# A change to a kernel

A Trainium2 kernel in raw Bass. Each change is traced through the code before it is run; then its result is given, and at the end why.

## The inputs

From the reference program:

~~~python
D_MODEL = 1024
BATCH = 1
SEQ = 256
DEPTH = 2
NORM_EPS = 1e-6
GLA_HEADS = 4
GLA_DV = D_MODEL // 8
GLA_DK = GLA_DV // 2
GLA_LOWRANK = 16
GLA_TAU = 16.0
GLA_CHUNK = 64
NSA_HEADS = 8
NSA_KV_GROUPS = 2
NSA_HEAD_DIM = D_MODEL // 16
CMP_BLOCK = 32
CMP_STRIDE = 16
CMP_HIDDEN = 4 * NSA_HEAD_DIM
SEL_BLOCK = 64
N_SELECT = 8
WINDOW = 512
Q_BLOCK = 128
D_INNER = 2 * D_MODEL
SSM_HEAD_DIM = 64
SSM_HEADS = D_INNER // SSM_HEAD_DIM
SSM_GROUPS = 4
SSM_STATE = 128
CONV_K = 4
SSM_CHUNK = 64
CONV_CH = D_INNER + 2 * SSM_GROUPS * SSM_STATE
FFN_DENSE = ((8 * D_MODEL // 3 + 127) // 128) * 128
N_EXPERTS = 8
TOP_K = 2
FFN_EXPERT = 7 * D_MODEL // 2
N_EVEN = (DEPTH + 1) // 2
N_ODD = DEPTH // 2
HYB_SPLITS = (GLA_HEADS * GLA_DK, GLA_HEADS * GLA_DK, GLA_HEADS * GLA_DV, GLA_LOWRANK, GLA_HEADS * GLA_DV,
              NSA_HEADS * NSA_HEAD_DIM, 6 * NSA_KV_GROUPS * NSA_HEAD_DIM, 3 * NSA_HEADS)
HYB_IN = sum(HYB_SPLITS)
SSM_SPLITS = (D_INNER, CONV_CH, SSM_HEADS)
def setup_inputs(seed=0):
    out = dict(first_inputs(seed))
    for name, value in second_inputs(seed + 1).items():
        if name != "x":
            out[name + "_2"] = value
    return out
def setup_inputs(seed=0):
    import zlib
    import numpy as np
    out = dict(_drawn_inputs(seed))
    spreads = {}
    factors = {'gla_gk_bias': 5.784,
     'gla_out_norm': 2.71,
     'nsa_cmp_pe': 5.432,
     'dense_mod_b': 3.024,
     'ssm_conv_b': 5.208,
     'ssm_d': 3.36,
     'moe_mod_b': 2.785,
     'norm1_g_2': 3.643,
     'ev_conv_b_2': 8.0,
     'ev_ln_g_2': 7.684,
     'ev_ln_b_2': 8.0,
     'ev_lq1_2': 6.696,
     'ev_lk1_2': 8.0,
     'ev_lq2_2': 8.0,
     'ev_lk2_2': 8.0,
     'ev_subln_g_2': 6.443,
     'od_hy_short_b_2': 8.0,
     'od_hy_b1_2': 8.0,
     'od_hy_freq1_2': 8.0,
     'od_hy_b2_2': 8.0,
     'od_hy_freq2_2': 8.0,
     'od_dn_alog_f_2': 8.0,
     'od_dn_dtb_f_2': 6.907,
     'od_dn_dtb_b_2': 3.666,
     'od_dn_norm_g_2': 8.0}
    for name, (base, spread) in spreads.items():
        noise = np.random.default_rng([zlib.crc32(name.encode()), seed]).standard_normal(out[name].shape)
        drawn = base * np.exp(spread * noise) if base else spread * noise
        out[name] = jnp.asarray(drawn.astype(out[name].dtype))
    for name, factor in factors.items():
        out[name] = (out[name] * factor).astype(out[name].dtype)
    return out
~~~

## The kernel

This version passes the check below. Parts that the changes do not touch are left out, as marked.

~~~python
from contextlib import ExitStack
import concourse.bass as bass
from concourse import mybir
import numpy as np
F32 = mybir.dt.float32
F32R = mybir.dt.float32r
U32 = mybir.dt.uint32
I32 = mybir.dt.int32
ALU = mybir.AluOpType
ACT = mybir.ActivationFunctionType
AX = mybir.AxisListType
MUL, ADD, SUB, MAX, MIN = ALU.mult, ALU.add, ALU.subtract, ALU.max, ALU.min
# ... lines 13 to 39 left out
    at, n = {}, 0
    for name, k in table:
        at[name] = (n, k)
# ... lines 43 to 57 left out
        self.ap, self.name, self.before = ap, name, before
# ... lines 59 to 99 left out
    def wait_ge(self, *name):
        if not self.c.counting:
            self._wait(*self.c.value[name])
        return self
# ... lines 104 to 108 left out
    def own(self):
        if self.mine is not None:
            self._wait(*self.mine)
        return self.g
    def done(self, *name, empties=None, frees=()):
        sem = name[0].split(".")[0] + "_" + WHO[self.who]
        self.n[sem] = self.n.get(sem, 0) + 1
        self.mine = (sem, self.n[sem])
        if self.c.counting:
            assert len(name) == 1 or name not in self.c.value, name
            assert self.c.signaller.setdefault(name[0], self.who) == self.who, name
            self.c.value[name] = self.mine
            if empties is not None:
                self.c.emptied.setdefault(empties, []).append(self.mine)
            for i in frees:
                self.c.freed.setdefault(i, []).append(self.mine)
        return self.c.sem(sem), 1
# ... lines 126 to 148 left out
        self.at, self.size = 0, size
        self.ap = ctx.enter_context(nc.sbuf_tensor(f"AR{n}", [128, size], F32))
        self.fr = [ctx.enter_context(nc.sbuf_tensor(f"FR{n}_{i}", [128, k], F32R)) for i, k in enumerate(parts)]
    def get(self, size, pat=None, **kw):
        a = self.ap[:, self.at:self.at + size]
        self.at += size
        assert self.at <= self.size, self.at
        return a.rearrange(pat, **kw) if pat else a
# ... lines 157 to 160 left out
MODS = (("hyb_mod", 16, 1), ("hyb_gate", 8, 1), ("dense_mod", 24, 1), ("ssm_mod", 24, 1), ("moe_mod", 24, 1), ("ada0", 48, 2), ("ada1", 48, 2))
# ... lines 162 to 182 left out
        self.at, self.last_up = {}, {}
# ... lines 184 to 203 left out
        names, at, last = [], {}, {}
# ... lines 205 to 308 left out
        self.key, self.count, self.holds = {}, {}, {}
    def add(self, place, key):
        self.key[place] = key
    def take(self, allowed, tag, key):
        place = min(allowed, key=lambda x: (self.key[x], x))
        before = self.holds.get(place)
        self.key[place], self.holds[place] = key, tag
        self.count[place] = self.count.get(place, 0) + 1
        return place, self.count[place], before
def program(nc, W, CS, SM, XIN, OUT):
    with ExitStack() as ctx:
        def sb(name, shape, dt=F32):
            return ctx.enter_context(nc.sbuf_tensor(name, shape, dt))
# ... lines 322 to 331 left out
        with ExitStack() as first:
            HT_low = first.enter_context(nc.sbuf_tensor("HT_low", [128, 8, 512], F32R))
# ... lines 334 to 338 left out
        MN = {n: (sb("M_" + n, [128, nt, c]), sb("N_" + n, [128, 2, 8, c])) for n, nt, c in MODS}
# ... lines 340 to 346 left out
        index = {}
        for i, name in enumerate(order):
            index.setdefault(name, []).append(i)
        def slot(name, n):
            return index[name][n]
# ... lines 352 to 460 left out
        def mod_dve(g, s):
            def step(name, slots, j):
                M, N = MN[name]
# ... lines 464 to 516 left out
        def root_act(g, s, x, at, n, rows):
            s.wait_ge(x + ".sums")
            g.activation(RT[:, at:at + n], counts.bank(x + ".sums")[:, 0:n], ACT.Sqrt, bias=eps, scale=1.0 / rows).then_inc(
                *s.done(x + ".root", empties=(x + ".sums",)))
        def rstd_dve(g, s, x, at, n):
            s.wait_ge(x + ".root")
            g.reciprocal(RT[:, at:at + n], RT[:, at:at + n]).then_inc(*s.done(x + ".rstd"))
        def spread_pe(g, s, x, at, n):
            s.wait_ge(x + ".rstd")
            for t in range(n):
                if t % 4 == 0:
                    b = counts.take(x + ".wide", t // 4)
                    s.wait_emptied(b)
                ins = mm(g, b.ap[:, t % 4 * 128:t % 4 * 128 + 128], [(bc(RT[:, at + t:at + t + 1], (128, 128)), ident)])
                if t % 4 == 3 or t == n - 1:
                    ins.then_inc(*s.done(x + ".wide", t // 4))
# ... lines 533 to 575 left out
        def norm_dve(g, s, x, dst, weight, pair=None, M=None, shift_at=0, halves=(0,), between=None, first=None):
# ... lines 577 to 612 left out
        def down_slot(g, s, x, name, i, n, acc, rhs, ready, load=True, free=True, kks=(0, 1)):
# ... lines 614 to 634 left out
        def down_pe(g, s, x, name, n, rhs, ready, bg=None, load=True, free=True, later=None, steps=None):
            acc = down_begin(x)
# ... lines 637 to 641 left out
        def residual_dve(g, s, x, ready, M, gate_at, c=0):
            for m in range(8):
                s.wait_ge(*(("two", x, m // 2) if m < 6 else ready))
                ps = counts.bank(x, m // 2)[:, (m % 2) * 256:(m % 2) * 256 + 256]
                g.scalar_tensor_tensor(out=XT[:, c, m, :], in0=ps, scalar=M[:, gate_at + m, c:c + 1], in1=XT[:, c, m, :], op0=MUL,
                                       op1=ADD).then_inc(*s.done("res", x, m, empties=(x, m // 2) if m % 2 else None))
        class Splits:
# ... lines 649 to 653 left out
            def pair(self, i):
                return self.hi[:, i % self.parts, :], self.lo[:, i % self.parts, :]
# ... lines 656 to 661 left out
            def make_act(self, g, s, n):
                while self.made < n:
                    i = self.made
                    src, wait, _ = self.get(*self.names[i])
                    wait(s)
                    if i >= self.parts:
                        s.wait_ge(self.x + ".used", i - self.parts)
                    g.activation(self.pair(i)[0], src, ACT.Copy).then_inc(*s.done(self.x + ".hi", i))
                    self.made += 1
# ... lines 671 to 673 left out
            def make_dve(self, g, s, n):
                while self.made < n:
                    i = self.made
                    src, wait, sl = self.get(*self.names[i])
                    hi, lo = self.pair(i)
                    wait(s)
                    if i >= self.parts:
                        s.wait_ge(self.x + ".used", i - self.parts)
                    s.wait_ge(self.x + ".hi", i)
                    g.tensor_tensor(lo, src, hi.bitcast(F32), SUB).then_inc(*s.done(self.x + ".lo", i, frees=sl))
                    self.made += 1
        class InPlace(Splits):
            def __init__(self, x, names, hi, released, get):
                self.x, self.names, self.hi, self.released, self.get = x, names, hi, released, get
                self.made = 0
            def pair(self, i):
                return self.hi(i)[0], ring_low[:, where[slot(*self.names[i])][0], :]
            def make_act(self, g, s, n):
                while self.made < n:
                    i = self.made
                    src, wait, _ = self.get(*self.names[i])
                    wait(s)
                    for one in self.hi(i)[1]:
                        s.wait_ge(*one)
                    g.activation(self.pair(i)[0], src, ACT.Copy).then_inc(*s.done(self.x + ".hi", i))
                    self.made += 1
            def make_dve(self, g, s, n):
                while self.made < n:
                    i = self.made
                    src, wait, _ = self.get(*self.names[i])
                    high, low = self.pair(i)
                    wait(s)
                    s.wait_ge(self.x + ".hi", i)
                    g.tensor_tensor(low, src, high.bitcast(F32), SUB).then_inc(*s.done(self.x + ".lo", i))
                    self.made += 1
        def from_ring(name, n):
# ... lines 710 to 714 left out
        def down3(g, s, x, pair, i, n, acc, hid):
            w = [v.rearrange("p (k c) -> p k c", k=2) for v in pair]
            for kk, m in down_order(i == n - 1):
                h = m % 2
                if i == 0 and kk == 0:
                    s.wait_emptied(acc[m // 2])
                for j, (l, r) in enumerate(three([v[:, kk, m * 128:m * 128 + 128] for v in w], [v[:, kk, :] for v in hid])):
                    ins = g.matmul(acc[m // 2].ap[:, h * 256:h * 256 + 256], l, r,
                                   start=i == 0 and kk == 0 and h == 0 and j == 0,
                                   stop=i == n - 1 and kk == 1 and h == 1 and j == 2, skip_group_check=True)
                if i == n - 1 and kk == 1 and m in (1, 3, 5):
                    ins.then_inc(*s.done("two", x, m // 2))
            return ins
# ... lines 728 to 739 left out
        HY_LOW, HY_CMP, HY_QB, HY_SLC, HY_WIN, HY_K, HY_Q, HY_V, HY_R = 0, 1, 2, 4, 5, 6, 7, 8, 10
        hy = Stage()
        m_ = memory(1, 25900)
        with ExitStack() as first:
            hy.low = first.enter_context(nc.sbuf_tensor("hy_low", [128, 25900], F32R))
# ... lines 745 to 779 left out
        m_.at = mark_
# ... lines 781 to 791 left out
        def hybrid_high(i):
            at = hy.high_at[hy.names[i][1]]
            free = {2: [("hy.in", HY_K)], 3: [("hy.in", HY_V)], 4: [("hy.kte",), ("hy.kd",), ("hy.qd",)]}
# ... lines 795 to 803 left out
        def hybrid_pe(g, s, bg):
# ... lines 805 to 826 left out
            def rows3(u):
                pair, b = begin3(u)
# ... lines 829 to 831 left out
            def tokens3(u):
                pair, b = begin3(u)
# ... lines 834 to 1279 left out
        m_ = memory(2, 2400, (4 * SLOT, 4 * SLOT, 2048, 2048, 1536, 1536))
        de.fr, (de.HH, de.HL) = m_.fr[0:2], m_.fr[2:4]
        de.d = [x[:, :].rearrange("p (r k t) -> p r k t", r=3, k=2) for x in m_.fr[4:6]]
        de.hid = [m_.get(512, "p (k t) -> p k t", k=2) for _ in range(2)]
# ... lines 1284 to 1289 left out
        def dense_pe(g, s, bg):
# ... lines 1291 to 1295 left out
            acc = [counts.take("dn.down", m, keep=True) for m in range(4)]
# ... lines 1297 to 1382 left out
        m_ = memory(3, 25500, (384,))
        with ExitStack() as first:
            ma.low = first.enter_context(nc.sbuf_tensor("ma_low", [128, 25500], F32R))
# ... lines 1386 to 1429 left out
        def mamba_pe(g, s, bg):
# ... lines 1431 to 1559 left out
            acc = down_begin("ma.down")
# ... lines 1561 to 1649 left out
        def mamba_dve(g, s, bg):
# ... lines 1651 to 1699 left out
            def low(q):
                for k in range(4 * q, 4 * q + 4):
                    s.wait_ge("ma.yhi", k)
                    g.tensor_tensor(ma.ylo[:, k, :], ma.y[:, k, :], ma.yhi[:, k, :].bitcast(F32), SUB).then_inc(*s.done("ma.ylo", k))
# ... lines 1704 to 1741 left out
        m_ = memory(4, 25900)
# ... lines 1743 to 1763 left out
        mo.hid = [mo.hid2[i // 2][:, i % 2 * 256:i % 2 * 256 + 256].rearrange("p (k j) -> p k j", k=2) for i in range(4)]
# ... lines 1765 to 1806 left out
        def route_act(g, s):
# ... lines 1808 to 1810 left out
            for x in range(2):
                for n in range(2):
                    s.wait_ge("mo.htm_ps", x, n)
                    g.activation(mo.htm[:, x, n * 512:n * 512 + 512], counts.bank("mo.htm", x, n)[:, :], ACT.Copy).then_inc(
# ... lines 1815 to 1818 left out
        def experts_sel_dve(g, s, p, key, e):
            rows = line_of(p).rows(e)
            for x in range(2):
                if e:
                    s.wait_ge(p + ".gather", e - 1, 1)
                s.own().tensor_scalar(mo.Sel[:, x, 0:rows], cs("iota")[:, 0:rows], key[:, x, e:e + 1], None, ALU.is_equal).then_inc(*s.done(p + ".sel0", e, x))
        def experts_gates_dve(g, s, p, key, gate, e):
            for x in range(2):
                if e:
                    s.wait_ge(p + ".sgt", e - 1)
                s.own().tensor_scalar(mo.SG[:, x, :], cs("iota"), key[:, x, e:e + 1], gate[:, x, e:e + 1], ALU.is_equal, MUL).then_inc(*s.done(p + ".sel", e, x))
        def rank_dve(g, s):
            n = counts.bank("mo.rank")[:, 16:24]
            size, rank, low, over = [mo.hid2[1][:, 8 * i:8 * i + 8] for i in range(4)]
# ... lines 1833 to 1839 left out
            g.tensor_scalar(low, rank, 3.5, 32.0, ALU.is_gt, MUL).then_inc(*s.done("mo.order"))
# ... lines 1841 to 1847 left out
            s.own().tensor_tensor(over, n, low, ADD).then_inc(*s.done("mo.order", empties=("mo.rank",)))
# ... lines 1849 to 1851 left out
            g.scalar_tensor_tensor(out=mo.keys[1], in0=mo.keys[0], scalar=-float(CAP), in1=bc(low.unsqueeze(1), (128, 2, 8)), op0=ADD, op1=ADD).then_inc(
                *s.done("mo.key"))
            s.own().tensor_scalar(mo.keys[2], mo.keys[1], -float(CAP), None, ADD).then_inc(*s.done("mo.key"))
        def route_dve(g, s, bg):
# ... lines 1856 to 1866 left out
            s.own().tensor_tensor(d[:, 0, :], mo.v8[:, :, 1], mo.v8[:, :, 0], SUB).then_inc(*s.done("mo.gap"))
# ... lines 1868 to 1877 left out
            g.tensor_tensor(mo.keys[0], ps[:, 0:16].rearrange("p (t e) -> p t e", t=2), mo.M, MUL).then_inc(*s.done("mo.key"))
            s.own().tensor_scalar(mo.keys[0], mo.keys[0], -1.0, None, ADD).then_inc(*s.done("mo.key"))
# ... lines 1880 to 1893 left out
        def experts_pe(g, s, p, load_flag=None):
            line, acc = line_of(p), {}
# ... lines 1896 to 1909 left out
            def up(b):
# ... lines 1911 to 1915 left out
                for j, h in enumerate(line.halves(b)):
# ... lines 1917 to 1929 left out
                    ins.then_inc(*s.done(p + ".up", b, j, frees=used_up))
# ... lines 1931 to 1936 left out
            def down(n):
# ... lines 1938 to 1955 left out
                ins.then_inc(*s.done(p + ".down", n, frees=(tag,)))
# ... lines 1957 to 1985 left out
        def experts_act(g, s, p, load_flag=None):
            line = line_of(p)
            def prep(e):
                rows = line.rows(e)
                for n in range(2):
# ... lines 1991 to 1993 left out
                    g.activation(mo.hg[e % 2][:, 4 * n:4 * n + 4, 0:rows], counts.bank(p + ".gather", e, n)[:, 0:4 * rows].rearrange("p (k j) -> p k j", k=4),
                                 ACT.Copy).then_inc(*s.done(p + ".g", e, n, empties=(p + ".gather", e, n)))
# ... lines 1996 to 1998 left out
                g.activation(mo.ST[e % 2], counts.bank(p + ".sgt", e)[:, 0:256], ACT.Copy).then_inc(*s.done(p + ".st", e, empties=(p + ".sgt", e)))
# ... lines 2000 to 2004 left out
            def y(e):
# ... lines 2006 to 2010 left out
                ins.then_inc(*s.done(p + ".ya", e, empties=(p + ".acc", e, 0)))
# ... lines 2012 to 2025 left out
        def experts_dve(g, s, p, key, gate, load_flag=None):
# ... lines 2027 to 2041 left out
            def y(e):
# ... lines 2043 to 2045 left out
                if line.groups[e] == 3:
                    for q in range(4):
                        ins = g.tensor_copy(mo.Y[e % 2][group(2 + q // 2), q % 2 * 2:q % 2 * 2 + 2, :], pair2(counts.bank(p + ".acc", e, 1))[group(q), :, :])
                else:
                    for q in (2, 3):
                        ins = g.tensor_copy(mo.Y[e % 2][group(1), q % 2 * 2:q % 2 * 2 + 2, :], pair2(counts.bank(p + ".acc", e, 0))[group(q), :, :])
                ins.then_inc(*s.done(p + ".yd", e, empties=(p + ".acc", e, line.groups[e] - 2)))
            def scatter(e):
                for m in range(8):
# ... lines 2055 to 2059 left out
                    g.scalar_tensor_tensor(out=XT[:, 0, m, :], in0=ps, scalar=MN["moe_mod"][0][:, 16 + m, 0:1], in1=XT[:, 0, m, :], op0=MUL,
                                           op1=ADD).then_inc(*s.done(p + ".res", e, m, empties=(p + ".scat", e, m // 2) if m % 2 else None))
            prep(0)
            if p == "mo":
                norm_dve(g, s, "even", HT, mod_weight("ada0", 0), halves=(1,))
# ... lines 2065 to 2095 left out
        def moe_pe(g, s, bg):
# ... lines 2097 to 2100 left out
            again.passes(lambda p, key: experts_pe(g, s, p))
            counts.back_to(first)
        def moe_act(g, s):
# ... lines 2104 to 2107 left out
            again.passes(lambda p, key: experts_act(g, s, p))
        def moe_dve(g, s, bg):
# ... lines 2110 to 2112 left out
            again.passes(lambda p, key: experts_dve(g, s, p, key, mo.gm))
# ... lines 2114 to 2127 left out
            s.seen = seen
        ev = Stage()
        m_ = memory(5, 25952)
        with ExitStack() as first:
            ev.low = first.enter_context(nc.sbuf_tensor("ev_low", [128, 25952], F32R))
        ev.names = [("ev_in", 3), ("ev_in", 4)]
        ev.hhi, ev.hlo = [ev.low[:, at:at + 4096].rearrange("p (k t) -> p k t", k=8) for at in (14264, 10104)]
        ev.R = m_.get(512)
        ev.U = m_.get(4 * 2 * 286)
        ev.Uv = ev.U.rearrange("p (m s t) -> p m s t", m=4, s=2)
        ev.qT = m_.get(2048, "p (m t) -> p m t", m=4)
        ev.kT = m_.get(2048, "p (m t) -> p m t", m=4)
        ev.vt = m_.get(2048, "p (x c) -> p x c", x=4)
        ev.sgm = [m_.get(512) for _ in range(2)]
        ev.lam = m_.get(8)
        ev.lw = m_.get(128)
        ev.sc = [[m_.get(512) for _ in range(2)] for _ in range(3)]
        ev.PT = [m_.get(512) for _ in range(2)]
        ev.mx = m_.get(32)
        ev.su = m_.get(32)
        m_.at = 25952 - 4096
        ev.C = m_.get(2048, "p (m t) -> p m t", m=4)
        ev.oD = m_.get(2048, "p (m t) -> p m t", m=4)
        ev.sq = ev.U[:, 0:2048]
        ev.of = ev.oD.rearrange("p m t -> p (m t)")
        ev.idx = [(x, h) for x in range(4) for h in range(4)]
        def even_down(s, x):
            return counts.bank("ev.down", x)
        EV_U, EV_G, EV_Q, EV_K, EV_V = (0, 2), (1, 3), (4, 5), (6, 7), (8, 9)
# ... lines 2157 to 2162 stand in the diff
                for h in range(2):
                    ins = proj(g, slot("ev_in", n), h * 128, 128, counts.bank("ev.in", n, h)[:, a:b_], a, b_)
                    if a == 0:
                        ins.then_inc(*s.done("ev.in", n, h, frees=(slot("ev_in", n),) if h else ()))
            def begin(n):
                for h in range(2):
                    s.wait_emptied(counts.take("ev.in", n, h))
                wait_slot(s, slot("ev_in", n))
            w = even_splits()
            def rows3(n):
                for h in range(2):
                    b = counts.take("ev.in", n, h)
                    s.wait_emptied(b).wait_ge("ev.hlo", 0).wait_ge("ev.lo", n - 3)
                    up3(g, w.pair(n - 3), (ev.hhi, ev.hlo), h * 128, b.ap[:, :]).then_inc(
                        *s.done("ev.in", n, h, frees=(slot("ev_in", n),) if h else ()))
            def tokens(n):
                i = slot("ev_in", EV_V[n])
                wait_slot(s, i)
                for x in range(4):
# ... lines 2182 to 2185 left out
                    if x % 2:
                        ins.then_inc(*s.done("ev.v", n, x // 2, frees=(i,) if x == 3 else ()))
            def scores(t):
# ... lines 2189 to 2191 left out
                for m in range(2):
# ... lines 2193 to 2195 left out
                    mm(g, b.ap[:, 0:512 - k0], [(ev.qT[q, h, x * 128:x * 128 + 128], ev.kT[q, h, k0:512])]).then_inc(*s.done("ev.s_ps", t, m))
            def turned(i):
# ... lines 2198 to 2202 left out
                ins.then_inc(*s.done("ev.pt_ps", i))
            def values(i):
# ... lines 2205 to 2210 left out
                mm(g, held[0].ap[:, h * 128:h * 128 + 128], [(ev.vt[:, k0 + k, h * 128:h * 128 + 128], ev.PT[i % 2][:, k * 128:k * 128 + 128])
                                                             for k in range(4 - k0)]).then_inc(*s.done("ev.o_ps", i))
                if h == 3:
                    counts.drop("ev.o", x)
# ... lines 2215 to 2220 stand in the diff
            held, acc = [None], {}
            norm_done(s, "even", (1,))
            for n in range(3):
                begin(n)
# ... lines 2225 to 2245 left out
            for t in ev_steps:
# ... lines 2247 to 2253 left out
                if t == 1:
                    b = counts.take("ev.mean")
                    s.wait_emptied(b).wait_ge("ev.tap", 3, 30)
                    mm(g, b.ap[:, :], [(ones, ev.C[:, m, :]) for m in range(4)]).then_inc(*s.done("ev.mean_ps"))
                if t == 4:
                    b = counts.take("ev.var")
                    s.wait_emptied(b).wait_ge("ev.sq")
                    mm(g, b.ap[:, :], [(ones, ev.sq[:, m * 512:m * 512 + 512]) for m in range(4)]).then_inc(*s.done("ev.var_ps"))
            tiles_sums(0)
# ... lines 2263 to 2278 stand in the diff
                for h in range(2):
                    s.wait_ge("ev.in", EV_G[p], h)
                    if p:
                        s.wait_ge("ev.glu", h)
                    g.activation(ev.sgm[h].rearrange("p (s t) -> p s t", s=2), counts.bank("ev.in", EV_G[p], h)[:, :].rearrange("p (s t) -> p s t", s=2),
                                 ACT.Sigmoid).then_inc(*s.done("ev.gate", 2 * p + h, empties=("ev.in", EV_G[p], h)))
            def exps(t):
                x, h = ev.idx[t]
                n = 512 if x < 2 else 256
                if t >= 3:
                    s.wait_ge("ev.pt_ps", t - 3)
# ... lines 2290 to 2293 left out
            def turned(i):
                n = 512 if ev.idx[i][0] < 2 else 256
                s.wait_ge("ev.pt_ps", i)
                if i >= 2:
                    s.wait_ge("ev.o_ps", i - 2)
                g.activation(ev.PT[i % 2][:, 0:n], counts.bank("ev.pt", i)[:, 0:n], ACT.Copy).then_inc(*s.done("ev.pt", i, empties=("ev.pt", i)))
            def values(x):
                s.wait_ge("ev.o_ps", 4 * x + 3)
                g.activation(ev.oD[:, :, x * 128:x * 128 + 128], counts.bank("ev.o", x)[:, :].rearrange("p (h q) -> p h q", h=4),
                             ACT.Copy).then_inc(*s.done("ev.oD", x))
# ... lines 2304 to 2306 left out
            def smooth(m):
                s.wait_ge("ev.ln")
                g.activation(ev.C[:, m, :], ev.C[:, m, :], ACT.Silu, bias=sm("ln_b", m, m + 1), scale=sm("ln_g", m, m + 1)).then_inc(*s.done("ev.C", m))
            norm_act(g, s, "even", lambda h, k: s.wait_ge("norm.x", "fin0", k, 0))
            w = even_splits()
            def high(h):
                c = slice(h * 256, h * 256 + 256)
                s.own().activation(ev.hhi[:, :, c], HT[:, :, c], ACT.Copy).then_inc(*s.done("ev.hhi", h))
            high(1)
            shift_act(g, s, "even", MN["ada0"][0], 0)
            high(0)
            w.make_act(g, s, 1)
            s.wait_ge("ev.pad", 1)
            for p in range(2):
                for h in range(2):
                    m = 2 * p + h
                    s.wait_ge("ev.in", EV_U[p], h)
                    g.activation(ev.Uv[:, m, :, 15:271], counts.bank("ev.in", EV_U[p], h)[:, :].rearrange("p (s t) -> p s t", s=2), ACT.Copy).then_inc(
                        *s.done("ev.u", m, empties=("ev.in", EV_U[p], h)))
                    w.make_act(g, s, 2)
                gate(p)
            for n in range(4):
                for h in range(2):
                    i = EV_Q[0] + n
                    s.wait_ge("ev.in", i, h)
                    g.activation((ev.qT if n < 2 else ev.kT)[:, 2 * (n % 2) + h, :], counts.bank("ev.in", i, h)[:, :], ACT.Copy,
                                 scale=0.125 if n < 2 else 1.0).then_inc(*s.done("ev.qk", 2 * n + h, empties=("ev.in", i, h)))
            s.wait_ge("ev.lam0")
            g.activation(ev.lam[:, 0:2], ev.lam[:, 0:2], ACT.Exp).then_inc(*s.done("ev.lam1"))
            for n in range(2):
                for x in range(2):
                    s.wait_ge("ev.v", n, x)
                    g.activation(ev.vt[:, 2 * x:2 * x + 2, n * 256:n * 256 + 256], counts.bank("ev.v", n, x)[:, :].rearrange("p (x c) -> p x c", x=2),
                                 ACT.Copy).then_inc(*s.done("ev.vt", n, x, empties=("ev.v", n, x)))
            for t in ev_steps:
# ... lines 2342 to 2347 left out
                if t == 2:
                    s.wait_ge("ev.cent")
                    g.activation(ev.sq, ev.C.rearrange("p m t -> p (m t)"), ACT.Square).then_inc(*s.done("ev.sq"))
                if t == 5:
                    s.wait_ge("ev.var_ps")
                    for i in range(2):
                        c = slice(i * 256, i * 256 + 256)
                        g.activation(RN[:, c], counts.bank("ev.var")[:, c], ACT.Sqrt, bias=eps, scale=1.0 / 512).then_inc(
                            *s.done("ev.root", i, empties=("ev.var",) if i else None))
# ... lines 2357 to 2364 stand in the diff
            g.memset(ev.Uv[:, :, :, 271:286].rearrange("p m s t -> p (m s) t"), 0.0).then_inc(*s.done("ev.pad", 1))
            l4 = sm("lqk").rearrange("p (a b d) -> p a b d", a=2, b=2)
            lwv, lam = ev.lw.rearrange("p (a d) -> p a d", a=2), ev.lam
            g.tensor_tensor(lwv, l4[:, :, 0, :], l4[:, :, 1, :], MUL).then_inc(*s.done("ev.lw"))
            s.own().tensor_reduce(lam[:, 0:2], lwv, AX.X, ADD).then_inc(*s.done("ev.lam0"))
# ... lines 2370 to 2374 left out
            def convolve(n):
                for j, m in taps[0:2 * n]:
                    c2 = ev.C[:, m, :].rearrange("p (s t) -> p s t", s=2)
# ... lines 2378 to 2386 left out
            for h in (1, 0):
                c = slice(h * 256, h * 256 + 256)
                s.wait_ge("ev.hhi", h)
                g.tensor_tensor(ev.hlo[:, :, c], HT[:, :, c], ev.hhi[:, :, c].bitcast(F32), SUB).then_inc(*s.done("ev.hlo", h))
            w.make_dve(g, s, 2)
# ... lines 2392 to 2405 left out
            g.tensor_tensor(lam[:, 2:3], lam[:, 1:2], lam[:, 0:1], SUB).then_inc(*s.done("ev.lam", 0))
            s.own().tensor_scalar(lam[:, 3:4], lam[:, 2:3], -0.2, None, ADD).then_inc(*s.done("ev.lam", 1))
            s.own().tensor_scalar(lam[:, 4:5], sm("subln"), 0.8, None, MUL).then_inc(*s.done("ev.lam", 2))
            for t in range(17):
                if t < 16:
                    n = 512 if ev.idx[t][0] < 2 else 256
                    for m in range(2):
                        s.wait_ge("ev.s_ps", t, m)
                        g.tensor_reduce(ev.mx[:, 2 * t + m:2 * t + m + 1], counts.bank("ev.s", t, m)[:, 0:n], AX.X, MAX, negate=True).then_inc(
                            *s.done("ev.mx", t, m))
                if t >= 1:
# ... lines 2417 to 2421 left out
                    s.own().tensor_tensor(ev.su[:, c + 1:c + 2], ev.su[:, c + 1:c + 2], lam[:, 3:4], MUL).then_inc(*s.done("ev.cmb", i, 1))
# ... lines 2423 to 2426 left out
                if t == 2:
                    s.wait_ge("ev.mean_ps")
                    g.tensor_scalar(ev.R, counts.bank("ev.mean")[:, :], 1.0 / 512, None, MUL).then_inc(*s.done("ev.mean", empties=("ev.mean",)))
                    s.own().tensor_tensor(ev.C, ev.C, bc(ev.R.unsqueeze(1), (128, 4, 512)), SUB).then_inc(*s.done("ev.cent"))
                if t in (7, 8):
                    c = slice((t - 7) * 256, (t - 7) * 256 + 256)
                    s.wait_ge("ev.root", t - 7)
                    g.reciprocal(RN[:, c], RN[:, c]).then_inc(*s.done("ev.rstd", t - 7))
                if t in (9, 10):
                    m = slice(2 * (t - 9), 2 * (t - 9) + 2)
# ... lines 2437 to 2449 stand in the diff
            T_ = 512 - 256 * q_
            m_ = memory(6 + 2 * q_, 6144 if q_ else 1088, (PARTS * SLOT, PARTS * SLOT, 8 * T_, 8 * T_, 1536, 1536))
            ml[q_].fr = m_.fr[0:2]
            ml[q_].HS = m_.fr[2:4]
            ml[q_].d = [x[:, :].rearrange("p (r k t) -> p r k t", r=3, k=2) for x in m_.fr[4:6]]
            ml[q_].hid = [m_.get(512, "p (k t) -> p k t", k=2) for _ in range(2)]
# ... lines 2456 to 2466 left out
        def mlp_pe(g, s, q, bg):
# ... lines 2468 to 2470 left out
            w = Splits(p, m.names, m.fr, PARTS, from_ring)
            for c in range(T // 256):
                hs = [x[:, :, c * 256:c * 256 + 256] for x in mlp_pairs(q)]
                for r in range(17):
                    n = 16 * c + r
                    if r < 16:
                        i = w.next()
                        b = counts.take(p + ".up", n)
                        s.wait_emptied(b).wait_ge(p + ".lo", i)
                        if r == 0:
                            up3_by_k(g, s, p, c, hs, [
                                (w.pair(i), 0, b.ap[:, 0:256], True, None),
                                (w.pair(i), 128, b.ap[:, 256:512], False, lambda: s.done(p + ".used", i))])
                        else:
                            for h in range(2):
                                ins = up3(g, w.pair(i), hs, h * 128, b.ap[:, h * 256:h * 256 + 256])
                            ins.then_inc(*s.done(p + ".used", i))
                    if n == 1 and q == 0:
                        down_end("ev.down1")
                    if r == 1:
                        acc = [counts.take(f"{p}.down{c}", k, keep=True) for k in range(4)]
                    if r:
                        i = w.next()
                        s.wait_ge(p + ".lo", i).wait_ge(p + ".d_lo", n - 1)
                        down3(g, s, f"{p}.down{c}", w.pair(i), r - 1, 16, acc, [x[:, (n - 1) % 3, :, :] for x in m.d]).then_inc(*s.done(p + ".used", i))
# ... lines 2496 to 2503 left out
        def mlp_act(g, s, q):
            m, p, T = ml[q], f"m{q}", 512 - 256 * q
            w = Splits(p, m.names, m.fr, PARTS, from_ring)
            if q:
                w.make_act(g, s, 3)
            norm_act(g, s, p, mlp_ready(s, q))
            w.make_act(g, s, 1)
            shift_act(g, s, p, MN[f"ada{q}"][0], 24, mlp_pairs(q)[0])
            if q == 0:
                w.make_act(g, s, 3)
            for c in range(T // 256):
                for r in range(17):
                    n = 16 * c + r
                    if r < 16:
                        w.act(g, s, 2)
                        s.wait_ge(p + ".used", m.at[f"m{q}_1", n])
                        if n >= 2:
                            s.wait_ge(p + ".d_lo", n - 2)
                        g.activation(m.hid[n % 2], pair2(counts.bank(p + ".up", n)), ACT.Relu).then_inc(*s.done(p + ".relu", n, empties=(p + ".up", n)))
                        s.wait_ge(p + ".hid", n)
                        if n >= 3:
                            s.wait_ge(p + ".used", m.at[f"m{q}_2", n - 3])
                        g.activation(m.d[0][:, n % 3, :, :], m.hid[n % 2], ACT.Copy).then_inc(*s.done(p + ".d_hi", n))
# ... lines 2527 to 2532 left out
                    if n == 16 + 11:
                        shift_act(g, s, "odd", MN["ada1"][0], 0)
# ... lines 2535 to 2538 left out
                    if n == 7 and q == 0:
                        shift_act(g, s, p, MN[f"ada{q}"][0], 24, mlp_pairs(q)[0], (1,))
            s.mark(p + ".end")
        def mlp_dve(g, s, q, bg):
            m, p, T = ml[q], f"m{q}", 512 - 256 * q
            w = Splits(p, m.names, m.fr, PARTS, from_ring)
            if q:
                w.make_dve(g, s, 3)
                residual_dve(g, s, "od.down", ("down", "od.down", 3), MN["ada1"][0], 16)
            if q == 0:
                fold_dve(g, s, p)
            norm_dve(g, s, p, HT, mod_weight(f"ada{q}", 1), mlp_pairs(q), MN[f"ada{q}"][0], 24, first=lambda: w.make_dve(g, s, 1))
            if q == 0:
                w.make_dve(g, s, 3)
                residual_dve(g, s, "ev.down1", ("down", "ev.down1", 3), MN["ada0"][0], 16, 1)
            for c in range(T // 256):
                for r in range(17):
                    n = 16 * c + r
                    if r < 16:
                        w.dve(g, s, 2)
                        x = m.hid[n % 2]
                        s.wait_ge(p + ".relu", n)
                        g.tensor_tensor(x, x, x, MUL).then_inc(*s.done(p + ".hid", n))
                        s.wait_ge(p + ".d_hi", n)
                        s.wait_ge(p + ".hid", n)
                        if n >= 3:
                            s.wait_ge(p + ".used", m.at[f"m{q}_2", n - 3])
                        g.tensor_tensor(m.d[1][:, n % 3, :, :], x, m.d[0][:, n % 3, :, :].bitcast(F32), SUB).then_inc(*s.done(p + ".d_lo", n))
# ... lines 2567 to 2575 left out
                    if n == 7 and q == 0:
                        norm_dve(g, s, p, HT, mod_weight(f"ada{q}", 1), mlp_pairs(q), MN[f"ada{q}"][0], 24, (1,))
                residual_dve(g, s, f"{p}.down{c}", (p + ".used", m.at[f"m{q}_2", 16 * c + 15]), MN[f"ada{q}"][0], 40, c)
            s.mark(p + ".end")
        od = Stage()
        m_ = memory(7, 25900)
# ... lines 2582 to 2612 left out
        lent = [slot("w3", 0), slot("od_in", 14), slot("od_in", 13)]
# ... lines 2614 to 2625 left out
        od.at = [x.rearrange("p (x h c) -> p x h c", x=2, h=4) for x in (kv_[:, 3072:3584], RN[:, :])]
# ... lines 2627 to 2634 left out
        od.S = [[kv_[:, 1024 * d + 512 * i:1024 * d + 512 * i + 512].rearrange("p (h v) -> p h v", h=4) for i in range(2)] for d in range(2)]
# ... lines 2636 to 2644 left out
        class Halves:
# ... lines 2646 to 2648 left out
            def pair(self, u):
                h = u % 2 * 128
                return od.his[u % 4], ring_low[:, where[self.slots[u // 2]][0], :].rearrange("p (k c) -> p k c", k=8)[:, :, h:h + 128]
            def whole(self, u):
                return by8(self.slots[u // 2])[:, :, u % 2 * 128:u % 2 * 128 + 128]
            def make_act(self, g, s, n):
                for u in range(self.made, n):
                    wait_slot(s, self.slots[u // 2])
                    if u >= 4:
                        s.wait_ge(*half_used(u - 4))
                    g.activation(self.pair(u)[0], self.whole(u), ACT.Copy).then_inc(*s.done("od.w_hi", u))
                self.made = n
            def make_dve(self, g, s, n):
                for u in range(self.made, n):
                    high, low = self.pair(u)
                    wait_slot(s, self.slots[u // 2])
                    s.wait_ge("od.w_hi", u)
                    g.tensor_tensor(low, self.whole(u), high.bitcast(F32), SUB).then_inc(*s.done("od.w_lo", u))
                self.made = n
# ... lines 2668 to 2689 left out
        def odd_pe(g, s, bg):
# ... lines 2691 to 2696 left out
            def both(name, i):
                b = counts.take(name, i)
                s.wait_emptied(b)
                if i < 3:
# ... lines 2701 to 2704 left out
                    ins.then_inc(*s.done(name, i, frees=(sl,)))
# ... lines 2706 to 2709 left out
                half(u + 1, b.ap[:, 256:512], 256).then_inc(*s.done(name, i, frees=(slot("od_in", i + 1),)))
            def kv(n):
                s.wait_ge("od.xlo", 1)
                for h in range(2):
                    b = counts.take("od.kv", 2 * n + h)
                    s.wait_emptied(b)
                    half(14 + 2 * n + h, b.ap[:, :], 512).then_inc(*s.done("od.kv", 2 * n + h, frees=(slot("od_in", 11 + n),) if h and n < 2 else ()))
# ... lines 2717 to 2742 left out
            ins.then_inc(*s.done("od.bgr_ps", frees=(i,)))
# ... lines 2744 to 2900 left out
            def outputs(i):
                for h in range(4):
                    for d in range(2):
# ... lines 2904 to 2909 left out
                        if h == 3:
                            ins.then_inc(*s.done("od.o_ps", d, i))
# ... lines 2912 to 2962 left out
            acc = down_begin("od.down")
            def out(i, ready, kks=(0, 1)):
                down_slot(g, s, "od.down", "od_out", i, 4, acc, lambda k: od.zH[:, k % 4, :] if k < 4 else heads4(od.of)[:, k % 4, :], ready, kks=kks)
            out(0, [("od.z", 1, 3)])
            sums_pe(g, s, "od.rms", [[(t, od.osq[:, t * 128:t * 128 + 128]) for t in range(8)]], lambda k: s.wait_ge("od.osq"))
# ... lines 2968 to 2974 left out
        def odd_act(g, s):
            def raw(i):
                s.wait_ge("od.in", i)
                b = counts.bank("od.in", i)
                if i < 2:
                    g.activation(od.rq[:, 2 * i:2 * i + 2, 2:258], pair2(b), ACT.Copy).then_inc(*s.done("od.raw", i, empties=("od.in", i)))
                elif i < 4:
                    g.activation(od.gs[:, 2 * i - 4:2 * i - 2, :], pair2(b), ACT.Silu).then_inc(*s.done("od.raw", i, empties=("od.in", i)))
                else:
                    m = 2 * (i - 4)
                    g.activation(od.rv[:, m:m + 2, 1:257], pair2(b), ACT.Copy).then_inc(*s.done("od.raw", i, empties=("od.in", i)))
# ... lines 2986 to 2988 left out
            def rkv(n):
                for m in (2 * n, 2 * n + 1):
# ... lines 2991 to 2993 left out
                    g.activation(od.rkv[:, m, :, 2:258], counts.bank("od.kv", m)[:, :].rearrange("p (s t) -> p s t", s=2), ACT.Copy).then_inc(
# ... lines 2995 to 3007 left out
            def filters(o):
                for j in range(4):
                    s.wait_ge("od.F_ps", o, j)
                    g.activation(od.F2[o][:, j, :], counts.bank("od.F", o, j)[:, :], ACT.Copy).then_inc(*s.done("od.F", o, j, empties=("od.F", o, j)))
            def tokens(o):
                for x in range(2):
                    s.wait_ge("od.utm_ps", o, x)
                    g.activation(od.utm[:, x, :], counts.bank("od.utm", o, x)[:, :], ACT.Copy).then_inc(*s.done("od.utm", o, x, empties=("od.utm", o, x)))
            def forward(o):
                for j in range(4):
# ... lines 3018 to 3020 left out
                    g.activation(od.U[o][:, j, :], counts.bank("od.U", o, j)[:, :], ACT.Copy).then_inc(*s.done("od.U", o, j, empties=("od.U", o, j)))
# ... lines 3022 to 3613 left out
def dft():
# ... lines 3615 to 3624 left out
    I = np.concatenate([2 * np.cos(th), -2 * sn], 1) / 512
    I[:, 0] = 1.0 / 512
    I[:, 256] = alt / 512
    I = I.T
    tile = lambda m: m.reshape(-1, 128, m.shape[1]).transpose(1, 0, 2).reshape(128, -1)
    f = np.float32
    hi, lo = np.log(1e-2) / 0.3, np.log(1e-2) / 1.5
# ... lines 3632 to 3677 left out
def weights(x):
# ... lines 3679 to 3690 left out
    low = cat([w[:, 1024:1040], np.zeros((1024, 16), np.float32), w[:, 2832:2856]], 1)
# ... lines 3692 to 3734 left out
~~~

## The check

Each version is built for the chip and then run in the instruction-level simulator with its race detector on. The run must end, and the outputs must be finite and agree with the reference within bounds. A version can fail by a data race, a semaphore race, a deadlock, NaN or inf, wrong values, a read of memory that it has not written, or a refusal by the build. The simulator fills memory that was never written with NaN and refuses most reads of bytes that still belong to an earlier tile.

## Change 1, to the kernel above

~~~diff
--- before.py
+++ after.py
@@ -2157,6 +2157,15 @@
         rope_order = [0, 4, 1, 5, 2, 6, 3, 7]
         def even_splits():
             return InPlace("ev", ev.names, lambda i: (ev.low[:, (18360, 23904)[i]:(20408, 25952)[i]], []), None, from_ring)
+        def part(at):
+            return ev.low[:, at:at + 1024].rearrange("p (m t) -> p m t", m=4)
+        ev.C_low, ev.oD_low = [ev.low[:, 25952 - at:25952 - at + 2048].rearrange("p (m t) -> p m t", m=4) for at in (4096, 2048)]
+        ev.parts = {"C": (part(4848), ev.C_low[:, :, 256:512]), 0: (part(5872), ev.oD_low[:, :, 0:256]), 1: (part(10104), ev.oD_low[:, :, 256:512])}
+        ev.out_names = [("ev_out", i) for i in (2, 3, 0, 1)]
+        def even_out_splits():
+            at = (14264, 16312, 18360, 2800)
+            free = ([("ev.in", 4, 1)], [("ev.in", 4, 1)], [("ev.in", 3, 1), ("down", "ev.down0", 0)], [("ev.s_ps", 15, 1), ("down", "ev.down0", 1)])
+            return InPlace("eo", ev.out_names, lambda i: (ev.low[:, at[i]:at[i] + 2048], free[i]), None, from_ring)
         ev_steps = range(19)
         def even_pe(g, s, bg):
             def rows(n, a, b_):
@@ -2215,6 +2224,14 @@
             def tiles_sums(p):
                 sums_pe(g, s, f"ev.rms{p}", [[(4 * x + h, ev.sq[:, (8 * p + 4 * x + h) * 128:(8 * p + 4 * x + h) * 128 + 128]) for h in range(4)] for x in range(2)],
                         lambda x: s.wait_ge("ev.osq", 2 * p + x))
+            v = even_out_splits()
+            def out3(c, i):
+                key = "C" if i < 2 else c
+                j = ev.out_names.index(("ev_out", i))
+                s.wait_ge("eo.lo", j).wait_ge("ev.part", key)
+                hid = [x[:, 2 * (i % 2):2 * (i % 2) + 2, :] for x in ev.parts[key]]
+                down3(g, s, f"ev.down{c}", v.pair(j), i, 4, acc[c], hid).then_inc(
+                    *s.done("down", f"ev.down{c}", i, frees=(slot("ev_out", i),) if c else ()))
             def out(c, i, ready):
                 down_slot(g, s, f"ev.down{c}", "ev_out", i, 4, acc[c], lambda k: (ev.C if k < 4 else ev.oD)[:, k % 4, c * 256:c * 256 + 256], ready,
                           load=c == 0, free=c == 1)
@@ -2263,16 +2280,16 @@
             acc[0] = down_begin("ev.down0")
             out(0, 0, [("ev.C", 1)])
             tiles_sums(1)
+            spread_pe(g, s, "ev.rms0", 9, 8)
             out(0, 1, [("ev.C", 3)])
-            spread_pe(g, s, "ev.rms0", 9, 8)
-            out(0, 2, [("ev.og", 1)])
             spread_pe(g, s, "ev.rms1", 17, 8)
-            out(0, 3, [])
+            out3(0, 2)
+            out3(0, 3)
             down_end("ev.down0")
             acc[1] = down_begin("ev.down1")
             for i in range(4):
-                out(1, i, [("ev.og", 3)] if i == 2 else [])
-                if i == 0:
+                out3(1, i)
+                if i == 1:
                     norm_pe(g, s, "m0")
         def even_act(g, s):
             def gate(p):
@@ -2357,8 +2374,18 @@
                 if t in (16, 17):
                     for m in (2 * (t - 16), 2 * (t - 16) + 1):
                         smooth(m)
-            for p in range(2):
-                root_act(g, s, f"ev.rms{p}", 9 + 8 * p, 8, 128)
+            v = even_out_splits()
+            root_act(g, s, "ev.rms0", 9, 8, 128)
+            v.make_act(g, s, 2)
+            s.wait_ge("ev.s_ps", 15, 1)
+            s.own().activation(ev.parts["C"][0], ev.C[:, :, 256:512], ACT.Copy).then_inc(*s.done("ev.high", "C"))
+            root_act(g, s, "ev.rms1", 17, 8, 128)
+            v.make_act(g, s, 3)
+            s.wait_ge("ev.og", 1)
+            g.activation(ev.parts[0][0], ev.oD[:, :, 0:256], ACT.Copy).then_inc(*s.done("ev.high", 0))
+            v.make_act(g, s, 4)
+            s.wait_ge("ev.og", 3).wait_ge("ev.pt_ps", 15)
+            g.activation(ev.parts[1][0], ev.oD[:, :, 256:512], ACT.Copy).then_inc(*s.done("ev.high", 1))
         def even_dve(g, s, bg):
             norm_dve(g, s, "even", HT, mod_weight("ada0", 0))
             g.memset(ev.Uv[:, :, :, 0:15].rearrange("p m s t -> p (m s) t"), 0.0).then_inc(*s.done("ev.pad", 0))
@@ -2437,13 +2464,25 @@
                     s.wait_ge("ev.rstd", 1)
                     g.tensor_tensor(ev.C[:, m, :], ev.C[:, m, :], bc(RN[:, :].unsqueeze(1), (128, 2, 512)), MUL).then_inc(
                         *(s.done("ev.ln") if t == 10 else s.done("ev.ln0")))
+            v = even_out_splits()
+            def low(key):
+                s.wait_ge("ev.high", key)
+                o = ev.C[:, :, 256:512] if key == "C" else ev.oD[:, :, 256 * key:256 * key + 256]
+                g.tensor_tensor(ev.parts[key][1], o, ev.parts[key][0].bitcast(F32), SUB).then_inc(*s.done("ev.part", key))
+            rstd_dve(g, s, "ev.rms0", 9, 8)
+            v.make_dve(g, s, 2)
             for x in range(4):
-                if x % 2 == 0:
-                    rstd_dve(g, s, f"ev.rms{x // 2}", 9 + 4 * x, 8)
+                if x == 2:
+                    low("C")
+                    rstd_dve(g, s, "ev.rms1", 17, 8)
+                    v.make_dve(g, s, 3)
+                    low(0)
                 s.wait_ge(f"ev.rms{x // 2}.wide", x % 2).wait_ge("ev.osq", x)
                 o = ev.oD[:, :, x * 128:x * 128 + 128]
                 g.scalar_tensor_tensor(out=o, in0=o, scalar=lam[:, 4:5], in1=counts.bank(f"ev.rms{x // 2}.wide", x % 2)[:, :].rearrange(
                     "p (h q) -> p h q", h=4), op0=MUL, op1=MUL).then_inc(*s.done("ev.og", x, empties=(f"ev.rms{x // 2}.wide", x % 2)))
+            v.make_dve(g, s, 4)
+            low(1)
             residual_dve(g, s, "ev.down0", ("down", "ev.down0", 3), MN["ada0"][0], 16, 0)
         ml = [Stage(), Stage()]
         for q_ in range(2):
~~~

### Trace

1. Hunks in order.
   - Hunk 1: adds `ev.parts` (high/low pairs for C and both halves of oD) and `even_out_splits`, with high buffers at 14264, 16312, 18360 and 2800. Lows go in place in `ring_low`.
   - Hunk 2: adds `out3`, which waits `eo.lo` and `ev.part`, calls `down3`, and signals `down`.
   - Hunk 3: PE order changes. Both spreads move earlier, `out3` replaces four-byte products for slots 2 and 3 of down0 and all of down1, and `norm_pe(g, s, "m0")` moves from i=0 to i=1.
   - Hunk 4: ACT makes the highs (`eo.hi`, `ev.high`).
   - Hunk 5: DVE makes the lows (`eo.lo`, `ev.part`).

2. Arena map in words.
   - R 0–512, U 512–2800, qT 2800–4848, kT 4848–6896, vt 6896–8944, sgm to 9968, lam to 9976, lw to 10104.
   - sc 10104–13176, PT to 14200, mx and su to 14264, C 21856–23904, oD 23904–25952.
   - `ev.hhi` is 14264–18360, `ev.hlo` 10104–14200, and the old `ev` highs are 18360–20408 and 23904–25952.
   - The constants line up with the `m_.get` sums. `ev.C_low` starts at 25952-4096 = 21856 and `ev.oD_low` at 23904, so both lie exactly on C and oD.

3. Do the new highs overwrite live bytes of the even stage?
   - Highs 0 and 1 lie on hhi and wait ("ev.in", 4, 1), the last three-pass read.
   - High 2 lies on the first `ev` high and waits ("ev.in", 3, 1). High 3 lies on qT and waits ("ev.s_ps", 15, 1).
   - Part C (4848–5872) and part 0 (5872–6896) lie on kT, behind `s.wait_ge("ev.s_ps", 15, 1)` on ACT.
   - Part 1 (10104–11128) is sc[0]. Exponent step 15 uses 15 mod 3 = 0, that same buffer, and `wait_ge("ev.pt_ps", 15)` closes its last read.

4. Are in-place lows written over weights still needed as fp32? Down0 reads `ev_out` 0 and 1 as fp32. Their highs wait ("down", "ev.down0", 0) and (…, 1), and each low waits its high, so those reads are over. `ev_out` 2 and 3 are never read as fp32 by PE now. C columns 0–255 stay fp32; only 256–511 become low.

5. ACT reads C after its own `smooth`. `s.own()` waits for the latest ACT mark, `eo.hi` 1, issued after the smooths. ScalarE is strict FIFO, and the increment fires on completion. The wait covers them.

6. Shapes: `part` is 4×256, sliced to [128, 2, 256]; `down3` takes `v[:, kk, :]`, 256 columns. The 2048-word highs split k=2 into 1024, matching m*128 up to 1024. Bank start: for down1, i=0 runs `down3` with its `wait_emptied`, and for down0, slot 0 still goes through `down_slot`. The "two" marks come from i=3, m 1, 3, 5, which `residual_dve` waits.

7. Is there a cycle?
   - PE: out(0,0), sums 1, spread rms0, out(0,1), spread rms1, out3(0,2), out3(0,3), then down1.
   - DVE: rstd0, lows 0 and 1, og 0 and 1, low C, rstd1, low 2, part 0, og 2 and 3, low 3, part 1, residual.
   - ACT: root0, highs 0 and 1, high C, root1, high 2 (needs down0 0), part 0 (og 1), high 3 (down0 1), part 1 (og 3).
   - Spread rms1 needs rstd1, which needs root1, whose sums PE issued earlier. High 2 needs only out(0,0). Banks for rms1.wide can be emptied by root1 and og 0, which precede rstd1. No cycle appears.

8. What reuses the arena while down1 still runs? The m0 stage has `memory(6 + 2 * q_, ... 1088, (PARTS * SLOT, PARTS * SLOT, 8 * T_, 8 * T_, 1536, 1536))` with T_ = 512. SLOT follows from the 2048-word pairs; the dense stage sums to 2400+16384+4096+3072 = 25952, confirming it. PARTS must be at least 3, since `w.make_act(g, s, 3)` precedes any `.used`. For q=1 the sum is 13312+4096·PARTS, so PARTS=3 gives 25600 and 4 would exceed 25952. Laid out in order from the same base (the memory constructor is not fully printed):
   - AR 0–1088, fr[0] 1088–7232, fr[1] 7232–13376.
   - HS[0] 13376–17472, HS[1] 17472–21568.
   - d 21568–24640.

9. Before the change, PE read only C and oD, 21856 and up, during down1. Those overlap only m0's `d`, written after `m0.up`, which PE issues after down1. Now out3(1,0) reads 18360–20408 and part C; out3(1,1) reads 2800–4848 and part C; out3(1,2) reads 14264–16312; out3(1,3) reads 16312–18360; the last two also read 10104–11128.

10. Does the moved `norm_pe` close this? It follows out3(1,1). Matmuls complete in program order, so an m0 write that depends on its PE sums is ordered after out3(1,0) and (1,1). That protects high 3 and part C from m0's first split at 1088–3136. It says nothing about out3(1,2) and out3(1,3), which come after it on PE.

11. Which writes follow the norm on the other engines? ACT runs `norm_act`, `w.make_act(g, s, 1)`, then `shift_act(... mlp_pairs(q)[0])`. DVE runs `norm_dve` with `mlp_pairs(q)`. If the pair is HS (the body of `mlp_pairs` is left out), half 0 for k=2 lies at 13376+1024 = 14400–14656, inside the 14264–16312 read by out3(1,2). For k=6 it is 16448–16704, inside out3(1,3)'s weights. HS[1] for k=0 is 17472–17728, also inside the latter.

12. Is there a wait on down1 before them? Printed `mlp_act` has none before the shift. In `mlp_dve` the only one, `residual_dve(g, s, "ev.down1", ...)`, stands after `norm_dve` and `w.make_dve(g, s, 3)`. `Splits` waits `.used` only for i ≥ parts. The bodies of `mlp_ready` and `shift_act` are left out. A wait there on down1's end would defeat placing the norm inside down1.

13. Second place: `w.make_dve(g, s, 3)` writes m0 low 1 at 7232+2048 = 9280–11328, over part 1's high at 10104–11128. out3(1,2) and out3(1,3) read that. The split waits its ring slot and high, neither printed as following down1.

14. Weighing: even-stage reuse, waits and bank order hold. The uncovered places are m0's HS and second low split, written by ACT and DVE while PE may still read the new highs for out3(1,2) and out3(1,3). No printed wait orders them, so a race detector should report that before any numeric comparison. The remaining doubt is the unprinted helpers and the exact placement of m0's tensors. The forecast is a data race in SBUF between m0's norm or split writes and the last products of down1.

Verdict before the run: it fails with a data race (chance of passing: 27 in 100).

### Result

The version failed with a data race.

~~~text
RaceCondition: Single-core race (core 0)
WRITE(FR6_3) without proper synchronization with prior op READ(ev_low) which is PE instruction #8836, but this WRITE is only synchronized with PE instructions through #8777.
Prior Instruction I-23886 :  PE Matmult out=[dt.float32@ps0_set+256:[[512, 128], [1, 256]]] in=[dt.float32r@ev_low_set+25696:[[25952, 128], [1, 256]], dt.float32r@ev_low_set+17464:[[25952, 128], [1, 128]]] start_tensor_calc=False stop_tensor_calc=False tile_size=(128, 128) tile_position=(0, 0) 
Current Instruction I-34966 : DVE TensorScalarPtr wait:S[s_norm_act]>=121 out=[dt.float32r@FR6_3_set:[[4096, 128], [1, 256]]] in=[dt.float32@HT_set:[[4096, 128], [1, 256]], dt.float32@M_ada0_set+48:[[96, 128], [1, 1]], dt.float32@FR6_2_set:[[4096, 128], [1, 256]]] op0=AluOpType.add reverse0=False op1=AluOpType.subtract reverse1=False apply_transpose=False is_tensor_scalar_addr=False is_scalar_tensor_tensor=True is_tensor_tensor_scan=False negate_second_output=False  update:S[s_norm_dve]++1
~~~

## Trying a fix

Step 11 found this: DVE writes FR6_3, m0's HS[1], at k=0 while PE #8836 reads ev_low 17464, inside out3(1, 3)'s weights. Synchronization through #8777 likely ends at norm_pe, under `if i == 1:`. All of down1's reads must precede it; placing it after slot 3 also covers step 13.

~~~diff
--- before.py
+++ after.py
@@ -2290,5 +2290,5 @@
             for i in range(4):
                 out3(1, i)
-                if i == 1:
+                if i == 3:
                     norm_pe(g, s, "m0")
         def even_act(g, s):
~~~

PE now issues all four out3(1, i) before m0's norm products, so the completion that leads to the norm, HS and split writes on ACT and DVE also covers every read of the even highs and parts. The same four accumulator banks stay held, and no new wait or tile appears. The risk is an m0 write that the left-out helpers issue before those products, or wrong values that the race hid. Both look smaller than the cure. Chance of passing: 84 in 100.

The patched version passed the check.

The run confirms that ordering m0's norm behind `out3(1, 3)` removes the race; no chip ran it. It cures the fault but over-orders: the norm products need not wait, only the writes, so their overlap with down1's last two slots is given up. "All of down1's reads must precede it" is false; a wait on down1 before the writes would also serve. The link from #8777 to `norm_pe` was a guess at left-out lines. No other printed place needs mending.

## Why change 1 failed

Engines run independently, so a write over shared bytes needs an order behind the other engine's last read. The Trainium skill's page "Trainium Architecture — The Big Picture" calls unsynchronised concurrent access to the same memory a real hazard, and the message reports a write with no such order. Before the change no such order was needed here: down1's reads of the arena began at 22112, above the end of `HS[1]` at 21568. A chip could multiply overwritten weights, depending on timing; not run.

The trace in hindsight. The forecast was right. Steps 8, 9 and 11 decided it, with step 10's last sentence: the map puts `HS[1]`'s k=0 write inside high 1, as the message confirms.

Step 10 is right about the order but imprecise about the overlap in "protects high 3 and part C from m0's first split at 1088–3136". That split overlaps only high 3, at 2800–3136; part C starts at 4848 and is first met by the second split, 3136–5184.

Steps 11 and 12 rested on left-out bodies. The message settles that the pair is `FR6_2` and `FR6_3` and that no hidden wait covers the end of down1. It also supports three parts. Step 12's last sentence is too broad: a wait on down1's end in `shift_act`, before its writes, would still let the norm products run inside down1.

Step 13's second overlap, 9280–11328 over 10104–11128, stands in the code, but no message names it. The patched version keeps the overlap and orders it: the split writes follow the norm, and the norm products now follow all of down1 on PE.

To carry over. When a change makes the last instructions of a stage read new scratch, lay the next stage's tensors over the same arena and check that each overlapping write is ordered behind those reads. A wait on the reading matmul, or on a later matmul of the same engine, gives that order; a wait on a norm product issued before them does not.
